# Sharing the softmax normalisation of the latent attention loop between the Scalar and Vector engines

A Trainium2 kernel in raw Bass, reviewed for correctness before it was run.

## The reference

~~~python
import jax, jax.numpy as jnp
from jax import lax
import numpy as np
D_MODEL = 2048
BATCH = 1
SEQ = 256
DEPTH = 2
GRID_W = 64
CTX_LEN = 256
N_MIXERS = 2
N_HEADS = 16
N_KV_HEADS = 4
HEAD_DIM = D_MODEL // N_HEADS
KV_GROUP = N_HEADS // N_KV_HEADS
KV_DIM = N_KV_HEADS * HEAD_DIM
QKV_DIM = D_MODEL + 2 * KV_DIM
ROPE_THETA = 10000.0
Q_BLOCK = 128
N_FOURIER_GROUPS = 8
FOURIER_GROUP_DIM = D_MODEL // N_FOURIER_GROUPS
D_FF = 4 * D_MODEL
N_MOD = 6
EPS = 1e-6
N_ATTN_LAYERS = (DEPTH + N_MIXERS - 1) // N_MIXERS
N_FOURIER_LAYERS = DEPTH // N_MIXERS
kernel_name = "hybrid_gqa_fourier_dit_block"
def rms_norm(x, g):
    xf = x.astype(jnp.float32)
    y = xf * lax.rsqrt(jnp.mean(xf * xf, axis=-1, keepdims=True) + EPS)
    return (y * g.astype(jnp.float32)).astype(x.dtype)
def modulate(h, shift, scale):
    return h * (1 + scale) + shift
def axial_rope_angles(n_tokens):
    rows = n_tokens // GRID_W
    row = jnp.broadcast_to(jnp.arange(rows)[:, None], (rows, GRID_W)).reshape(-1)
    col = jnp.broadcast_to(jnp.arange(GRID_W)[None, :], (rows, GRID_W)).reshape(-1)
    n_freq = HEAD_DIM // 4
    inv_freq = ROPE_THETA ** (-jnp.arange(n_freq, dtype=jnp.float32) / n_freq)
    ang = jnp.concatenate([row.astype(jnp.float32)[:, None] * inv_freq,
                           col.astype(jnp.float32)[:, None] * inv_freq], axis=-1)
    return jnp.cos(ang), jnp.sin(ang)
def apply_rope(x, cos, sin):
    xp = x.astype(jnp.float32).reshape(x.shape[:-1] + (HEAD_DIM // 2, 2))
    x0, x1 = xp[..., 0], xp[..., 1]
    c = cos[None, :, None, :]
    s = sin[None, :, None, :]
    out = jnp.stack([x0 * c - x1 * s, x0 * s + x1 * c], axis=-1)
    return out.reshape(x.shape).astype(x.dtype)
def project_kv(h, w_kv, k_gain):
    b, n, _ = h.shape
    kv = h @ w_kv
    k, v = jnp.split(kv, 2, axis=-1)
    k = rms_norm(k.reshape(b, n, N_KV_HEADS, HEAD_DIM), k_gain)
    v = v.reshape(b, n, N_KV_HEADS, HEAD_DIM)
    return k, v
def project_qkv(h, w_qkv, q_gain, k_gain):
    b, n, _ = h.shape
    q = rms_norm((h @ w_qkv[:, :D_MODEL]).reshape(b, n, N_HEADS, HEAD_DIM), q_gain)
    k, v = project_kv(h, w_qkv[:, D_MODEL:], k_gain)
    return q, k, v
def latent_attention(q_lat, k_lat, v_lat, k_ctx, v_ctx):
    b, s = q_lat.shape[:2]
    n_blocks = s // Q_BLOCK
    qb = jnp.moveaxis(q_lat.reshape(b, n_blocks, Q_BLOCK, N_KV_HEADS, KV_GROUP, HEAD_DIM), 1, 0)
    scale = HEAD_DIM ** -0.5
    def one_block(q):
        logits = jnp.concatenate([
            jnp.einsum('bqkgd,bskd->bkgqs', q, k_lat),
            jnp.einsum('bqkgd,bskd->bkgqs', q, k_ctx)], axis=-1).astype(jnp.float32) * scale
        p = jax.nn.softmax(logits, axis=-1).astype(v_lat.dtype)
        return (jnp.einsum('bkgqs,bskd->bqkgd', p[..., :s], v_lat)
                + jnp.einsum('bkgqs,bskd->bqkgd', p[..., s:], v_ctx))
    o = lax.map(one_block, qb)
    return jnp.moveaxis(o, 0, 1).reshape(b, s, D_MODEL)
def context_attention(q_ctx, k_ctx, v_ctx):
    b, l = q_ctx.shape[:2]
    q = q_ctx.reshape(b, l, N_KV_HEADS, KV_GROUP, HEAD_DIM)
    logits = jnp.einsum('bqkgd,bskd->bkgqs', q, k_ctx).astype(jnp.float32) * (HEAD_DIM ** -0.5)
    p = jax.nn.softmax(logits, axis=-1).astype(v_ctx.dtype)
    return jnp.einsum('bkgqs,bskd->bqkgd', p, v_ctx).reshape(b, l, D_MODEL)
def fourier_mix(h, w_o):
    b, n, _ = h.shape
    hg = h.astype(jnp.float32).reshape(b, n, N_FOURIER_GROUPS, FOURIER_GROUP_DIM)
    y = jnp.fft.fftn(hg, axes=(1, 3), norm="ortho").real
    return y.reshape(b, n, D_MODEL).astype(h.dtype) @ w_o
def sq_relu_mlp(h, w1, w2):
    return jnp.square(jax.nn.relu(h @ w1)) @ w2
def setup_inputs(seed: int = 0) -> dict:
    key = jax.random.key(seed)
    ks = jax.random.split(key, 16)
    f32 = jnp.float32
    def normal(k, shape, std):
        return jax.random.normal(k, shape, f32) * std
    return {
        "x": normal(ks[0], (BATCH, SEQ, D_MODEL), 1.0),
        "c": normal(ks[1], (BATCH, D_MODEL), 1.0),
        "ctx": normal(ks[2], (BATCH, CTX_LEN, D_MODEL), 1.0),
        "c_ctx": normal(ks[3], (D_MODEL,), 1.0),
        "ada_w": normal(ks[4], (DEPTH, D_MODEL, N_MOD * D_MODEL), 0.02),
        "ada_b": normal(ks[5], (DEPTH, N_MOD * D_MODEL), 0.05),
        "norm_mix_g": 1.0 + normal(ks[6], (DEPTH, D_MODEL), 0.02),
        "norm_mlp_g": 1.0 + normal(ks[7], (DEPTH, D_MODEL), 0.02),
        "attn_w_qkv": normal(ks[8], (N_ATTN_LAYERS, D_MODEL, QKV_DIM), D_MODEL ** -0.5),
        "attn_q_norm_g": 1.0 + normal(ks[9], (N_ATTN_LAYERS, HEAD_DIM), 0.02),
        "attn_k_norm_g": 1.0 + normal(ks[10], (N_ATTN_LAYERS, HEAD_DIM), 0.02),
        "attn_w_o": normal(ks[11], (N_ATTN_LAYERS, D_MODEL, D_MODEL), D_MODEL ** -0.5),
        "fourier_w_o": normal(ks[12], (N_FOURIER_LAYERS, D_MODEL, D_MODEL), D_MODEL ** -0.5),
        "mlp_w1": normal(ks[13], (DEPTH, D_MODEL, D_FF), D_MODEL ** -0.5),
        "mlp_w2": normal(ks[14], (DEPTH, D_FF, D_MODEL), D_FF ** -0.5),
        "final_norm_g": 1.0 + normal(ks[15], (D_MODEL,), 0.02),
    }
def reference(x, c, ctx, c_ctx, ada_w, ada_b, norm_mix_g, norm_mlp_g, attn_w_qkv, attn_q_norm_g,
              attn_k_norm_g, attn_w_o, fourier_w_o, mlp_w1, mlp_w2, final_norm_g):
    cos, sin = axial_rope_angles(x.shape[1])
    silu_c = jax.nn.silu(c)
    silu_cc = jax.nn.silu(c_ctx)
    for i in range(DEPTH):
        mixer = i % N_MIXERS
        j = i // N_MIXERS
        ctx_read_later = any(l % N_MIXERS == 0 for l in range(i + 1, DEPTH))
        mod_lat = (silu_c @ ada_w[i] + ada_b[i])[:, None, :]
        sh1, sc1, g1, sh2, sc2, g2 = jnp.split(mod_lat, N_MOD, axis=-1)
        mod_ctx = silu_cc @ ada_w[i] + ada_b[i]
        csh1, csc1, cg1, csh2, csc2, cg2 = jnp.split(mod_ctx, N_MOD, axis=-1)
        h_lat = modulate(rms_norm(x, norm_mix_g[i]), sh1, sc1)
        if mixer == 0 or ctx_read_later:
            h_ctx = modulate(rms_norm(ctx, norm_mix_g[i]), csh1, csc1)
        if mixer == 0:
            q_l, k_l, v_l = project_qkv(h_lat, attn_w_qkv[j], attn_q_norm_g[j], attn_k_norm_g[j])
            q_l = apply_rope(q_l, cos, sin)
            k_l = apply_rope(k_l, cos, sin)
            if ctx_read_later:
                q_c, k_c, v_c = project_qkv(h_ctx, attn_w_qkv[j], attn_q_norm_g[j], attn_k_norm_g[j])
                o_ctx = context_attention(q_c, k_c, v_c) @ attn_w_o[j]
            else:
                k_c, v_c = project_kv(h_ctx, attn_w_qkv[j][:, D_MODEL:], attn_k_norm_g[j])
            o_lat = latent_attention(q_l, k_l, v_l, k_c, v_c) @ attn_w_o[j]
        else:
            o_lat = fourier_mix(h_lat, fourier_w_o[j])
            if ctx_read_later:
                o_ctx = fourier_mix(h_ctx, fourier_w_o[j])
        x = x + g1 * o_lat
        x = x + g2 * sq_relu_mlp(modulate(rms_norm(x, norm_mlp_g[i]), sh2, sc2), mlp_w1[i], mlp_w2[i])
        if ctx_read_later:
            ctx = ctx + cg1 * o_ctx
            ctx = ctx + cg2 * sq_relu_mlp(modulate(rms_norm(ctx, norm_mlp_g[i]), csh2, csc2),
                                          mlp_w1[i], mlp_w2[i])
    return rms_norm(x, final_norm_g)
_drawn_inputs = setup_inputs
def setup_inputs(seed=0):
    import zlib
    import numpy as np
    out = dict(_drawn_inputs(seed))
    spreads = {}
    factors = {'norm_mix_g': 8.0,
     'norm_mlp_g': 2.786,
     'attn_q_norm_g': 8.0,
     'attn_k_norm_g': 8.0,
     'final_norm_g': 2.774}
    for name, (base, spread) in spreads.items():
        noise = np.random.default_rng([zlib.crc32(name.encode()), seed]).standard_normal(out[name].shape)
        drawn = base * np.exp(spread * noise) if base else spread * noise
        out[name] = __import__('jax').numpy.asarray(drawn.astype(out[name].dtype))
    for name, factor in factors.items():
        out[name] = (out[name] * factor).astype(out[name].dtype)
    return out
~~~

## The kernel before

This version passed the check below.

Parts that the change does not touch are left out, as marked.

~~~python
from contextlib import ExitStack
import numpy as np
import concourse.bass as bass
from concourse import mybir
F32 = mybir.dt.float32
F32R = mybir.dt.float32r
ALU = mybir.AluOpType
ACT = mybir.ActivationFunctionType
AX_X = mybir.AxisListType.X
P = 128
D = 2048
KT = D // P
T = 256
HEADS, KV_HEADS, HD = 16, 4, 128
D_FF = 8192
FT = D_FF // P
GRID_W = 64
EPS = 1e-6
ROOT_D = float(D) ** 0.5
ROOT_HD = float(HD) ** 0.5
SCALE = float(HD) ** -0.5
NC = 1024
RAW = 3
SPLIT = 4
LOOKAHEAD = 4
QKV = 48
P_WO = (24, 168)
P_UP = (40, 184)
P_DOWN = (104, 248)
SUMS = [(0, 2), (0, 3), (0, 4), (1, 0), (0, 5), (1, 1), (1, 2), (1, 3), (1, 4), (1, 5)]
ROWS = {0: 0, 4: 1, 6: 2, 9: 3}
COLS = {3: 0, 5: 1, 7: 2, 8: 3}
LAID = {3: 6, 5: 7, 7: 8, 8: 9}
FOURIER_STEPS = (1, 3, 4, 6, 7, 11, 13, 15, 19, 21, 23)
UP_STEPS = {0: (3, 4, 5), 1: (9,)}
ADA_AFTER = (1, 2, 4, 5, 7, 8, 10, 11)
# ... lines 37 to 41 left out
    return {42: 3, 82: 4, 122: 5} if l == 0 else {106: 9}
def picks(l):
    return {45: 3, 125: 5} if l == 0 else {}
def products_before(p):
    g, i = p // 6, p % 6
    return 16 * g + ((0, 2, 4, 6, 8, 12) if g < 3 else (0, 4, 8, 10, 12, 14))[i]
def column_block(p):
    return p % 6 if p < 18 else (4, 5, 0, 1, 2, 3)[p - 18]
def product_at(r):
    p = max(p for p in range(24) if products_before(p) <= r)
    return p, column_block(p), r - products_before(p)
def product_bank(r):
    return r % 6 if r < 48 else (0, 1, 3, 4, 5, 0, 1, 3, 4, 5, 0, 1, 3, 0, 1, 3)[r - 48]
def bank_before(r):
    return max(m for m in range(r) if product_bank(m) == product_bank(r))
def start_slot(n):
    return n if n < 7 else (n - 7) % 3
def vector_slot(i):
    if i < 8:
        return (7, 3)[i % 2]
    if 16 <= i < 48:
        return early_slot(i - 16)
    return i % 2
def early_slot(j):
    return (4, 5, 7, 2, 7, 2, 10, 10)[j] if j < 8 else (0, 8, 1, 9)[j % 4] if j < 16 else (8, 0, 9, 1)[j % 4]
EARLY_TENSOR = ((0, 1, 2, 3, 4, 5, 6, 7, 8, 10, 12, 14), (17, 19, 21, 23, 25, 27, 29, 31))
EARLY_VECTOR = ((9, 11, 13, 15), (16, 18, 20, 22, 24, 26, 28, 30))
def before_early(j):
    return max(p for p in range(j) if early_slot(p) == early_slot(j))
def tensor_count(j):
    return 32 + sum(p <= j for p in EARLY_TENSOR[0] + EARLY_TENSOR[1]) + (j >= KT)
def folded(v):
    return 32 + sum(len(EARLY_TENSOR[w]) + 1 for w in range(v))
def vector_halves(j):
    return 2 * sum(p <= j for p in EARLY_VECTOR[0] + EARLY_VECTOR[1])
def start_count(n):
    return sum(start_slot(m) == start_slot(n) for m in range(n + 1))
def vector_count(i):
    return sum(start_slot(m) == vector_slot(i) for m in range(32)) + sum(vector_slot(m) == vector_slot(i) for m in range(i + 1))
def summed_before(i):
    return i if i < 16 else i - 32
BLOCKED = (0, 2)
HEADS_AT = (1, 3, 7, 9, 11, 13)
ROTATE_AT = (0, 2, 5, 7, 9, 11)
SQUARES_AT = (0, 2, 3, 5)
WOVEN_SPLITS = (4, 8, 11, 12, 16, 21, 22, 25, 29, 33, 36)
WO_BANKS = (0, 1, 4, 5, 6, 7, 0, 1)
def ops_at(q):
    return tuple((j, 1) for j in range(8)) if q in BLOCKED else ((0, 2), (2, 2), (4, 2), (6, 1), (7, 1))
def ops_before(q):
    return sum(len(ops_at(p)) for p in range(q))
def full_before(q):
    return sum(4 if p in BLOCKED else 7 for p in range(q))
def row_count(v, b):
    return 4 * ROWS[v] + b + 1
def row_full(v):
    return row_count(v, 3)
V_C, V_CC, V_MIX, V_MLP = 0, 16, 32, 64
N_MISC = 96
def layer_block(nc, x, c, ctx_in, c_ctx, ada_w, ada_b, norm_mix_g, norm_mlp_g, w_qkv, q_g, k_g, w_o,
                fourier_w, w1, w2, final_g, ident_in, rope_in, dft_in, out):
    stack = ExitStack()
    base = [(nc.sbuf_base + 31) // 32 * 32]
    def place(name, shape, dt, at):
        return nc.alloc_sbuf_tensor_at(name, shape, dt, offset=at)
    def sb(name, shape, dt=F32):
        at = base[0]
        base[0] += (int(np.prod(shape[1:])) * 4 + 31) // 32 * 32
        return place(name, shape, dt, at)
    x_tm = sb("x_tm", [P, 2, D])
    hh_at = base[0]
    hh = sb("hh", [P, KT, 2, T], F32R)
    xT = place("xT", [P, KT, 2, T], F32, hh_at)[:, :, 1, :]
    h_hi, h_lo = hh[:, :, 0, :], hh[:, :, 1, :]
    shared = base[0]
    base[0] += 65536
    raw = sb("raw", [P, RAW, 2, NC])
    w_hi = sb("w_hi", [P, SPLIT, NC], F32R)
    w_lo = sb("w_lo", [P, SPLIT, NC], F32R)
    ada_raw_at = base[0]
    ada_raw = sb("ada_raw", [P, 2, D])
    ada_sum_at = base[0]
    ada_sum = sb("ada_sum", [P, D])
    g_row = sb("g_row", [P, D])
    ident = sb("ident", [P, P])
# ... lines 127 to 169 left out
    probT = place("probT", [P, 2, 4, T], F32, shared + 24576)
    prob = place("prob", [P, 3, 2 * T], F32, shared + 32768)
    nmax = place("nmax", [P, 32, 4], F32, shared + 38912)
    sum_down = place("sum_down", [P, D], F32, shared + 36864)
    def sum_of(v):
# ... lines 175 to 184 left out
    later_lo = place("later_lo", [P, 2, NC], F32R, ada_raw_at + 8192)
    gated = place("gated", [P, 2, 1024], F32, shared)
    junk = place("junk", [P, 1024], F32, shared + 45056)
    late_row = place("late_row", [P, D], F32, shared + 8192)
    y_rows = place("y_rows", [P, 2, D], F32, shared + 16384)
    hT = place("hT", [P, 4, 2, T], F32, shared + 36864)
    xn = place("xn", [P, 2, D], F32, shared + 49152)
    ps = stack.enter_context(nc.psum_tensor("ps", [P, 8, 512], F32))
    def sem(name):
        return stack.enter_context(nc.semaphore(name))
    raw_in = [sem(f"raw_in{i}") for i in range(RAW)]
    ada_in = [sem(f"ada_in{i}") for i in range(11)]
    c_in = sem("c_in")
    small_in = sem("small_in")
    x_in = sem("x_in")
    ctx_rows_in = sem("ctx_rows_in")
    rope_in_sem = sem("rope_in_sem")
    dft_in_sem = sem("dft_in_sem")
    ones_set = sem("ones_set")
    silu_zero = sem("silu_zero")
    c_T = sem("c_T")
    pick_ready = sem("pick_ready")
    c_ready = sem("c_ready")
    ada_mm = sem("ada_mm")
    rows_copied = sem("rows_copied")
    col_mm = sem("col_mm")
    prod_done = sem("prod_done")
    acc_out = sem("acc_out")
    acc_add = sem("acc_add")
    xs_done = sem("xs_done")
    xss_ready = sem("xss_ready")
    xroot_ready = sem("xroot_ready")
    xn_made = sem("xn_made")
    x_T = sem("x_T")
    x_T_out = sem("x_T_out")
    ctx_T = sem("ctx_T")
    ctx_T_out = sem("ctx_T_out")
    tab_ready = sem("tab_ready")
    turn_done = sem("turn_done")
    head_sq_done = sem("head_sq_done")
    k_root = sem("k_root")
    q_root = sem("q_root")
    epi_done = sem("epi_done")
    head_T = sem("head_T")
    head_T_out = sem("head_T_out")
    col_T = sem("col_T")
    rows_T = sem("rows_T")
    early_ready = sem("early_ready")
    early_used = sem("early_used")
    row_T = sem("row_T")
    row_ready = sem("row_ready")
    bias_in = sem("bias_in")
    biased = sem("biased")
    hi_ready = sem("hi_ready")
    lo_ready = sem("lo_ready")
    slice_done = sem("slice_done")
    ada_used = sem("ada_used")
    mod_ready = sem("mod_ready")
    vec_T = sem("vec_T")
    vec_ready = sem("vec_ready")
    sig_ready = sem("sig_ready")
    silu_ready = sem("silu_ready")
    start_mods = sem("start_mods")
    a_ready = sem("a_ready")
    eps_set = sem("eps_set")
    mod_done = sem("mod_done")
    hhi_ready = sem("hhi_ready")
    h_ready = sem("h_ready")
    dve_step = sem("dve_step")
    score_ready = sem("score_ready")
    max_ready = sem("max_ready")
    exp_ready = sem("exp_ready")
    prob_ready = sem("prob_ready")
    probT_ready = sem("probT_ready")
    probT_out = sem("probT_out")
    pv_ready = sem("pv_ready")
    o_hi_ready = sem("o_hi_ready")
    o_ready = sem("o_ready")
    bank_full = sem("bank_full")
    gated_ready = sem("gated_ready")
    x_blk = sem("x_blk")
    sq_done = sem("sq_done")
    ss_ready = sem("ss_ready")
    root_ready = sem("root_ready")
    xn_ready = sem("xn_ready")
# ... lines 270 to 422 left out
    def _(act):
        def split_hi(s):
# ... lines 425 to 435 left out
            elif s >= SPLIT:
                act.wait_ge(prod_done, products_before((s - SPLIT) // 2 + 1) if s < QKV + 2 else 64)
            act.activation(w_slot(s)[0], raw[:, piece % RAW, s % 2, :], ACT.Copy).then_inc(hi_ready, 1)
        def accumulator(cb, tt):
            return (k_acc[:, tt, :], v_acc[:, tt, :])[cb - 4] if cb >= 4 else q_acc[:, tt, 512 * cb:512 * (cb + 1)]
# ... lines 441 to 470 left out
        for i in range(8):
            act.wait_ge(x_T, i + 1)
            act.activation(xT[:, 2 * i:2 * i + 2, :], ps[:, i % 4, :].rearrange("p (a t) -> p a t", a=2),
                           ACT.Copy).then_inc(x_T_out, 1)
        def rows_out(g):
            act.wait_ge(ada_mm, 8 * g + 8)
            if g:
                act.wait_ge(col_mm, g)
            act.activation(ada_rows[:, :], ps[:, 6 + g % 2, :], ACT.Copy).then_inc(rows_copied, 1)
        def shape(g, n):
            src, dst, shift = ((xT, h_hi, mod_col), (ctxT, hc_hi, modc_col))[n]
# ... lines 482 to 484 left out
            for kt in range(4 * g, 4 * g + 4):
                act.activation(src[:, kt, :], src[:, kt, :], ACT.Identity, bias=shift[:, kt:kt + 1],
                               scale=a_col[:, n, kt:kt + 1]).then_inc(mod_done, 1)
            act.wait_ge(mod_done, 4 * (2 * g + n + 1))
            act.activation(dst[:, 4 * g:4 * g + 4, :], src[:, 4 * g:4 * g + 4, :], ACT.Copy).then_inc(hhi_ready, 1)
        def first_copy(r):
            p, cb, tt = product_at(r)
            act.wait_ge(prod_done, r + 1)
            act.activation(accumulator(cb, tt), ps[:, product_bank(r), :], ACT.Copy).then_inc(acc_out, 1)
        def head_squares(tile, src, sums):
            for h in range(4):
# ... lines 496 to 514 left out
        def heads_out(i, bank):
# ... lines 516 to 519 left out
            else:
                b, tt = (i - 4) // 2, i % 2
                dst = qT[:, 4 * b:4 * b + 4, tt * P:(tt + 1) * P]
            act.activation(dst, src, ACT.Copy).then_inc(head_T_out, 1)
        rows_out(0)
        shape(0, 0)
# ... lines 526 to 556 left out
                heads_out(0, 6)
                heads_out(1, 7)
            if p == 21:
                q_squares(0, 0)
                q_squares(0, 1)
                q_roots(0, 1)
                heads_out(2, 6)
                heads_out(3, 7)
        split_hi(46)
        split_hi(47)
        act.wait_ge(ada_mm, tensor_count(1))
        heads_out(4, 6)
        q_squares(1, 0)
        q_squares(1, 1)
        q_roots(1, 1)
        heads_out(5, 7)
        def row_out(i, blocks, bank0):
            row = ada_sum if i == 6 else g_row
            for b in blocks:
                act.wait_ge(row_T, row_full(6) if i == 6 else row_count(i, b))
                act.activation(row[:, 512 * b:512 * (b + 1)], ps[:, bank0 + b, :], ACT.Copy).then_inc(row_ready, 1)
        def rows_early(v):
            act.wait_ge(ada_mm, folded(v))
            if v == 2:
                act.wait_ge(col_mm, 5)
            act.activation(ada_rows[:, :], ps[:, 2, :], ACT.Copy).then_inc(rows_copied, 1)
        for n in range(38):
            if n < 32:
                h, tt = n // 2, n % 2
                act.wait_ge(max_ready, n + 1)
                if n >= 3:
                    act.wait_ge(probT_ready, n - 2)
                act.activation(prob[:, n % 3, :], ps[:, 4 + n % 2, :], ACT.Exp, bias=nmax[:, n, 1:2],
                               scale=q_rs[:, h, tt:tt + 1], accum_out=nmax[:, n, 2:3]).then_inc(exp_ready, 1)
            if n >= 5 and n % 2 == 1 and n < 37:
                h = (n - 5) // 2
                act.wait_ge(pv_ready, h + 1)
                if h == 0:
                    act.wait_ge(ada_mm, tensor_count(5))
                if h == 12:
                    act.wait_ge(ada_mm, folded(1))
                act.activation(h_hi[:, h, :], ps[:, 7, 0:T], ACT.Copy).then_inc(o_hi_ready, 1)
            m = n - 2
            if 0 <= m < 32:
                h, tt = m // 2, m % 2
                act.wait_ge(probT_ready, m + 1)
                if h >= 2:
                    act.wait_ge(pv_ready, h - 1)
                act.activation(probT[:, h % 2, :, tt * P:(tt + 1) * P],
                               ps[:, turned_bank(m), :].rearrange("p (s q) -> p s q", s=4), ACT.Copy).then_inc(probT_out, 1)
            if n in HEADS_AT:
                heads_out(6 + HEADS_AT.index(n), 7)
            if n + 1 in WOVEN_SPLITS:
                split_hi(QKV + WOVEN_SPLITS.index(n + 1))
            if n == 22:
                rows_early(1)
            if n in (16, 18, 20, 22):
                row_out(0, ((n - 16) // 2,), 7 - (n - 16) // 2)
            if n in SQUARES_AT:
                q_squares(2 + SQUARES_AT.index(n) // 2, SQUARES_AT.index(n) % 2)
            if n == 13:
                q_roots(2, 2)
            if n == 4:
                act.wait_ge(ada_mm, tensor_count(5))
                act.dma_start(g_row[0:1, :], ada_b[0:1, 2 * D:3 * D]).then_inc(bias_in, 16)
        split_hi(59)
        def square_banks(q, j, n):
            tt, nb, bank = bank_at(q, j)
            op, base = ops_at(q).index((j, n)), ops_before(q)
            act.wait_ge(x_blk, 8 * q + j + n)
            if q in BLOCKED:
                if base + op >= 2:
                    act.wait_ge(sq_done, base + max(op - 1, 0))
                part, at = nb, 512 * (op % 2)
            else:
                act.wait_ge(sq_done, base + min(op, 3))
                part, at = op - 2 * tt, 512 * (j % 2) if n == 1 else 0
            act.activation(junk[:, at:at + 512 * n], x_tm[:, tt, 512 * nb:512 * (nb + n)], ACT.Square,
                           accum_out=ss[:, 4 * tt + part:4 * tt + part + 1]).then_inc(sq_done, 1)
        def root_of(q, tt):
            act.wait_ge(ss_ready, 2 * q + tt + 1)
            act.activation(rstd[:, tt, 1:2], rstd[:, tt, 0:1], ACT.Sqrt, bias=eps_col[:, 2:3],
                           scale=1.0 / D).then_inc(root_ready, 1)
        def modulate(q, i, bank, shift, gained):
            act.wait_ge(xT_ready, 8 * q + i + 1)
# ... lines 642 to 645 left out
            for k in range(2):
                kt = 2 * i + k
                act.activation(hT[:, i % 4, k, :], ps[:, bank, k * T:(k + 1) * T], ACT.Identity, bias=shift[:, kt:kt + 1],
                               scale=a_col[:, q + 2, kt:kt + 1]).then_inc(hT_ready, 1)
        def scaled(tt, blocks):
            act.wait_ge(inverted, tt + 1)
            for b in blocks:
                cols = slice(512 * b, 512 * (b + 1))
                act.activation(y_rows[:, tt, cols], y_rows[:, tt, cols], ACT.Copy, scale=rstd[:, tt, 1:2]).then_inc(fin_act, 1)
        def stage_end(q, next_first):
            if q not in BLOCKED:
# ... lines 657 to 659 left out
                if q == 1:
                    act.wait_ge(rows_T, LAID[7] - 5)
                    act.activation(ada_rows[:, :], ps[:, 7, :], ACT.Copy).then_inc(rows_copied, 1)
                if q == 3:
                    scaled(0, range(4))
                square_banks(q, 4, 2)
                square_banks(q, 6, 1)
            else:
                if q == 2:
                    act.wait_ge(rows_T, LAID[8] - 5)
                    act.activation(ada_rows[:, :], ps[:, 2, :], ACT.Copy).then_inc(rows_copied, 1)
                square_banks(q, 6, 1)
                root_of(q, 0)
# ... lines 673 to 681 left out
        for l in range(2):
            if l == 1:
# ... lines 684 to 687 left out
                for g in range(9):
                    if g < 8:
                        for nt in range(2):
                            act.wait_ge(z_mm, 2 * g + nt + 1)
                            if g >= 2:
                                act.wait_ge(y_mm, g - 1)
                            act.activation(z_hi[:, g % 2, nt], z_bank(g, nt), ACT.Copy).then_inc(zhi_ready, 1)
                    if g + 2 < 8:
                        modulate(1, g + 2, 6 + g % 2, shift, 10)
                    if g >= 1:
                        act.wait_ge(y_mm, g)
                        act.activation(h_hi[:, 2 * g - 2:2 * g, :], ps[:, 4 + (g - 1) % 2, :].rearrange("p (a t) -> p a t", a=2),
                                       ACT.Copy, scale=1.0 / T).then_inc(yhi_ready, 1)
                    if 2 <= g < 6:
                        split_hi(2 * P_WO[1] + g - 2)
# ... lines 703 to 724 left out
            def b_half(blk):
                bank0 = 4 * (blk % 2)
                rows = u[:, 4 * blk:4 * blk + 4, :]
                act.wait_ge(slice_done, 2 * P_UP[l] - QKV + 8 * (blk + 1))
                act.activation(rows, ps[:, bank0:bank0 + 4, T:2 * T], ACT.Copy).then_inc(b_out, 1)
            def relu_square(blk):
                rows = u[:, 4 * blk:4 * blk + 4, :]
# ... lines 732 to 735 left out
            for s in range(128):
# ... lines 737 to 749 left out
                if s in turns(l) and turns(l)[s] in LAID:
                    v = turns(l)[s]
                    act.wait_ge(rows_T, LAID[v] - 5)
                    act.activation(ada_rows[:, :], ps[:, 4 * ((blk + 1) % 2), :], ACT.Copy).then_inc(rows_copied, 1)
                if s in turns(l) and turns(l)[s] in ROWS:
                    row_out(turns(l)[s], range(4), 4 * ((blk + 1) % 2))
            first = 2 * P_DOWN[l]
            def u_hi(i):
# ... lines 758 to 761 left out
                slot = 2 * (i % 8)
                act.activation(h_hi[:, slot:slot + 2, :], u[:, 2 * i:2 * i + 2, :], ACT.Copy).then_inc(uhi_ready, 1)
            act.wait_ge(u_ready, 16 * l + 15)
            for i in range(3):
# ... lines 766 to 772 left out
            for s in range(124):
# ... lines 774 to 781 left out
                if l == 0 and s == 104:
                    act.wait_ge(dft_in_sem, 16)
                    act.activation(dft_hi[:, :, :], dft[:, :, :], ACT.Copy).then_inc(dft_hi_ready, 1)
                if l == 0 and s == 44:
                    act.wait_ge(ulo_ready, 8)
                    act.dma_start(late_row[0:1, :], ada_b[1:2, 2 * D:3 * D]).then_inc(bias_in, 16)
                if l == 1 and s == 80:
                    act.wait_ge(ulo_ready, 32 + 8)
                    act.dma_start(late_row[:, :], final_g.partition_broadcast(P)).then_inc(fin_in, 16)
            stage_end(2 * l + 1, None)
    @block.vector
    def _(dve):
# ... lines 794 to 797 left out
        def ada_step(v, t):
# ... lines 799 to 817 left out
            if t == 0:
                ins = nc.vector.tensor_scalar(sum_of(v)[:, :], ring(slot), col, None, ALU.mult)
            else:
                ins = nc.vector.scalar_tensor_tensor(sum_of(v)[:, :], ring(slot), col, sum_of(v)[:, :],
                                                     ALU.mult, ALU.add)
            ins.then_inc(ada_used, 1)
        def add_bias(v, row):
# ... lines 825 to 838 left out
        def gain_tm(q, g0, col, v):
# ... lines 840 to 843 left out
            nc.vector.scalar_tensor_tensor(a_col[:, q + 2, :], mod_col[:, col:col + 16], 1.0, misc[:, g0:g0 + KT], ALU.add,
                                           ALU.mult).then_inc(a_ready, 1)
        steps = [0]
        def step(ins):
            ins.then_inc(dve_step, 1)
            steps[0] += 1
# ... lines 850 to 865 left out
        nc.vector.tensor_tensor(silu[:, :, 0:2], misc[:, 0:32].rearrange("p (a t) -> p t a", a=2),
                                sig[:, :].rearrange("p (a t) -> p t a", a=2), ALU.mult).then_inc(silu_ready, 1)
        def total_in(st):
            dve.wait_ge(xs_done, 4 * st + 4)
            nc.vector.tensor_reduce(rst_in[:, st, 0:1], ss_in[:, 4 * st:4 * st + 4], AX_X, ALU.add).then_inc(xss_ready, 1)
        def normed_in(st):
            src, dst = (x_tm, xn_in) if st < 2 else (c_rows, c_rows)
            dve.wait_ge(xroot_ready, st + 1)
            step(nc.vector.reciprocal(rst_in[:, st, 1:2], rst_in[:, st, 1:2]))
            for b in range(2):
                cols = slice(1024 * b, 1024 * (b + 1))
                nc.vector.tensor_scalar(dst[:, st % 2, cols], src[:, st % 2, cols], rst_in[:, st, 1:2], ROOT_D,
                                        ALU.mult, ALU.mult).then_inc(xn_made, 1)
        def take_mods(g):
            dve.wait_ge(col_mm, g + 1)
# ... lines 881 to 889 left out
            for v, dst in enumerate((mod_col, modc_col)):
                nc.vector.scalar_tensor_tensor(a_col[:, v, 4 * g:4 * g + 4], dst[:, 16 + 4 * g:20 + 4 * g], 1.0,
                                               misc[:, V_MIX + 4 * g:V_MIX + 4 * g + 4], ALU.add, ALU.mult).then_inc(a_ready, 1)
        def lower(g, n):
            src, hi, lo = ((xT, h_hi, h_lo), (ctxT, hc_hi, hc_lo))[n]
# ... lines 895 to 902 left out
        def tables():
            dve.wait_ge(rope_in_sem, 48)
            for qk in range(2):
                g = gains[:, qk:qk + 1, :]
                nc.vector.tensor_tensor(tab[:, qk, 0], rope[:, 0], g.to_broadcast([P, 2, HD]), ALU.mult).then_inc(tab_ready, 1)
                pair = g.rearrange("p a (i e) -> p a i e", e=2)
                sin = rope[:, 1].rearrange("p t (i e) -> p t i e", e=2)
                dst = tab[:, qk, 1].rearrange("p t (i e) -> p t i e", e=2)
                for e in range(2):
                    nc.vector.tensor_tensor(dst[:, :, :, e], sin[:, :, :, e], pair[:, :, :, 1 - e].to_broadcast([P, 2, HD // 2]),
                                            ALU.mult).then_inc(tab_ready, 1)
            dve.wait_ge(tab_ready, 6)
        def rotate(flat, qk, tt, slot):
# ... lines 916 to 919 left out
            for e in range(2):
                nc.vector.tensor_tensor(out[:, :, :, e], pairs[:, :, :, 1 - e], sin[:, :, :, e].to_broadcast([P, 4, HD // 2]),
                                        ALU.mult).then_inc(turn_done, 1)
            rotated[0] += 2
            dve.wait_ge(turn_done, rotated[0])
            step(nc.vector.tensor_tensor(src, src, tab[:, qk, 0, tt:tt + 1, :].to_broadcast([P, 4, HD]), ALU.mult))
            return nc.vector.tensor_tensor(flat, flat, turned[:, slot, :], ALU.add)
        rotated = [0]
        def k_epilogue(tt):
            if tt == 0:
                dve.wait_ge(k_root, 1)
                step(nc.vector.reciprocal(k_rs[:, :, :], k_rs[:, :, :]))
                step(nc.vector.tensor_scalar(k_rs[:, :, :], k_rs[:, :, :], ROOT_HD, None, ALU.mult))
            flat = k_acc[:, tt, :]
            k4 = flat.rearrange("p (h d) -> p h d", h=4)
            if tt < 2:
                step(rotate(flat, 1, tt, tt))
            else:
                step(nc.vector.tensor_tensor(k4, k4, gains[:, 1:2, :].to_broadcast([P, 4, HD]), ALU.mult))
            nc.vector.tensor_tensor(k4, k4, k_rs[:, tt, :].unsqueeze(2).to_broadcast([P, 4, HD]), ALU.mult).then_inc(epi_done, 1)
        def q_epilogue(b, tt):
            if b >= 2:
                dve.wait_ge(head_sq_done, 4 * (5 + 2 * b + tt))
            elif tt == 0:
                dve.wait_ge(q_root, b + 1)
                step(nc.vector.reciprocal(q_rs[:, 4 * b:4 * b + 4, :], q_rs[:, 4 * b:4 * b + 4, :]))
            if b or tt:
                dve.wait_ge(epi_done, 3 + 2 * b + tt)
# ... lines 948 to 994 left out
                if g < 3 and r % 16 == 12:
                    take_mods(g + 1)
                if g < 3 and r % 16 == 13:
                    lower(g + 1, 0)
                if g < 3 and r % 16 == 15:
                    lower(g + 1, 1)
        q_epilogue(0, 1)
        add_product(60)
        split_lo(46)
        split_lo(47)
        def early_sum(j, half):
            slot, v = vector_slot(16 + j), j // KT
            cols = slice(1024 * half, 1024 * (half + 1))
            dst, col = (spare[7], ada_sum)[v][:, cols], silu[:, j % KT, 0:1]
            dve.wait_ge(ada_in[slot], 16 * vector_count(16 + j))
            first = j == EARLY_VECTOR[v][0]
            if first and v == 0:
                dve.wait_ge(ada_mm, tensor_count(7))
            elif first:
                dve.wait_ge(row_T, row_full(0))
            if first:
                ins = nc.vector.tensor_scalar(dst, ring(slot)[:, cols], col, None, ALU.mult)
            else:
                dve.wait_ge(early_used, vector_halves(j) - 2)
                ins = nc.vector.scalar_tensor_tensor(dst, ring(slot)[:, cols], col, dst, ALU.mult, ALU.add)
            ins.then_inc(early_used, 1)
        def take_early(v):
            dve.wait_ge(col_mm, 4 + v)
            cols = slice(48 + 16 * (v - 1), 64 + 16 * (v - 1))
            nc.vector.tensor_tensor(mod_col[:, cols].rearrange("p (j f) -> p j f", j=4),
                                    ps[:, 2, 0:16].rearrange("p (f j) -> p j f", j=4),
                                    bias_col[:, cols].rearrange("p (j f) -> p j f", j=4), ALU.add).then_inc(early_ready, 1)
        for n in range(38):
            if n < 32:
                h, tt = n // 2, n % 2
                dve.wait_ge(score_ready, n + 1)
                step(nc.vector.tensor_reduce(nmax[:, n, 0:1], ps[:, 4 + n % 2, :], AX_X, ALU.max))
                nc.vector.scalar_tensor_tensor(nmax[:, n, 1:2], nmax[:, n, 0:1], -1.0, q_rs[:, h, tt:tt + 1], ALU.mult,
                                               ALU.mult).then_inc(max_ready, 1)
            m = n - 1
            if 0 <= m < 32:
                dve.wait_ge(exp_ready, m + 1)
                step(nc.vector.reciprocal(nmax[:, m, 3:4], nmax[:, m, 2:3]))
                nc.vector.tensor_scalar(prob[:, m % 3, :], prob[:, m % 3, :], nmax[:, m, 3:4], None, ALU.mult).then_inc(prob_ready, 1)
            if n in (1, 2, 4):
                add_product(60 + (1, 2, 3)[n // 2])
            if n in WOVEN_SPLITS:
                split_lo(QKV + WOVEN_SPLITS.index(n))
            if n in ROTATE_AT:
                q_epilogue(1 + ROTATE_AT.index(n) // 2, ROTATE_AT.index(n) % 2)
            if n >= 5 and n % 2 == 1 and n < 37:
                h = (n - 5) // 2
                dve.wait_ge(o_hi_ready, h + 1)
                nc.vector.tensor_tensor(h_lo[:, h, :], ps[:, 7, 0:T], h_hi[:, h, :].bitcast(F32), ALU.subtract).then_inc(o_ready, 1)
            if n in (0, 1, 3, 6, 10):
                ada_step(0, 11 + (0, 1, 3, 6, 10).index(n))
            if n == 15:
                dve.wait_ge(q_root, 3)
                step(nc.vector.reciprocal(q_rs[:, 8:16, :], q_rs[:, 8:16, :]))
            if n == 14:
                add_bias(0, g_row)
            if n == 24:
                take_early(1)
            if 13 <= n < 21 or 23 <= n < 37:
                early_sum((9 if n < 21 else 6) + (n - 13) // 2 * 2, (n - 13) % 2)
        split_lo(59)
        def gate_banks(q, j, n):
            tt, nb, bank = bank_at(q, j)
            cols = slice(512 * nb, 512 * (nb + n))
            last, op = j + n - 1, ops_at(q).index((j, n))
            if q in BLOCKED and tt == 0:
                dve.wait_ge(bank_full, full_before(q) + j // 2 + 1)
            elif q in BLOCKED:
                dve.wait_ge(slice_done, 2 * P_WO[q // 2] - QKV + 8 * (j // 2 + 1))
            elif last < 7:
                dve.wait_ge(bank_full, full_before(q) + last + 1)
            else:
                dve.wait_ge(slice_done, (2 * P_WO[1] + 32 if q == 2 else 2 * P_DOWN[q // 2] + 128) - QKV)
            if j == 0:
                dve.wait_ge(row_ready, row_full((0, 4, 6, 9)[q]))
            buf = gated[:, op % 2, 0:512 * n]
            nc.vector.tensor_tensor(buf.rearrange("p (a t) -> p a t", a=n), ps[:, bank:bank + n, :],
                                    (ada_sum if q == 2 else g_row)[:, cols].rearrange("p (a t) -> p a t", a=n), ALU.mult).then_inc(gated_ready, 1)
            dve.wait_ge(gated_ready, ops_before(q) + op + 1)
            nc.vector.tensor_tensor(x_tm[:, tt, cols], x_tm[:, tt, cols], buf, ALU.add).then_inc(x_blk, n)
        def total(q, tt):
# ... lines 1081 to 1083 left out
        def invert(q, tt):
            dve.wait_ge(root_ready, 2 * q + tt + 1)
            ins = nc.vector.reciprocal(rstd[:, tt, 1:2], rstd[:, tt, 1:2])
            if q == 3:
                ins.then_inc(inverted, 1)
                dve.wait_ge(inverted, tt + 1)
            else:
                step(ins)
        def normed(q, tt, b):
            cols = slice(512 * b, 512 * (b + 1))
            nc.vector.tensor_scalar(xn[:, tt, cols], x_tm[:, tt, cols], rstd[:, tt, 1:2], None, ALU.mult).then_inc(xn_ready, 1)
        def h_split(q, i):
            c0 = 8 * q + i
# ... lines 1097 to 1099 left out
            nc.vector.tensor_tensor(h_lo[:, 2 * i:2 * i + 2, :], hT[:, i % 4], h_hi[:, 2 * i:2 * i + 2, :].bitcast(F32),
                                    ALU.subtract).then_inc(hl_ready, 1)
        def stage_end(q, next_first, middle=None):
            if q in BLOCKED:
                gate_banks(q, 6, 1)
# ... lines 1105 to 1145 left out
            else:
                dve.wait_ge(weighted, 5)
                for b in range(2):
                    cols = slice(512 * b, 512 * (b + 1))
                    nc.vector.tensor_scalar(y_rows[:, 1, cols], y_rows[:, 1, cols], rstd[:, 1, 1:2], None,
                                            ALU.mult).then_inc(fin_dve, 1)
        def weigh(tt, b, n):
            cols = slice(512 * b, 512 * (b + n))
            if (tt, b) == (0, 0):
                dve.wait_ge(fin_in, 16)
            dve.wait_ge(x_blk, 8 * 3 + 4 * tt + b + n)
            nc.vector.tensor_tensor(y_rows[:, tt, cols], x_tm[:, tt, cols], late_row[:, cols], ALU.mult).then_inc(weighted, 1)
        for l in range(2):
            if l == 1:
                h_split(1, 0)
                h_split(1, 1)
                for g in range(9):
# ... lines 1163 to 1169 left out
                    if g >= 1:
                        dve.wait_ge(yhi_ready, g)
                        nc.vector.scalar_tensor_tensor(h_lo[:, 2 * g - 2:2 * g, :],
                                                       ps[:, 4 + (g - 1) % 2, :].rearrange("p (a t) -> p a t", a=2), 1.0 / T,
                                                       h_hi[:, 2 * g - 2:2 * g, :].bitcast(F32),
                                                       ALU.mult, ALU.subtract).then_inc(y_ready, 1)
                    if 2 <= g < 6:
                        split_lo(2 * P_WO[1] + g - 2)
# ... lines 1178 to 1202 left out
            def scales():
                take_col(v, 2)
                gain_tm(2, V_MLP + KT, 160, 8)
            stage_end(q, 2 * P_UP[l], scales if l else None)
            first = 2 * P_UP[l]
            h_split(q, 0)
# ... lines 1209 to 1247 left out
            for s in range(124):
# ... lines 1249 to 1259 left out
                if l == 0 and s >= 75 and (s - 75) * 16 // 41 > (s - 76) * 16 // 41 and (s - 75) * 16 // 41 < KT:
                    ada_step(7, (s - 75) * 16 // 41)
            stage_end(2 * l + 1, None)
    @block.tensor
    def _(pe):
# ... lines 1265 to 1417 left out
        def rows_last(first, tt, nb):
# ... lines 1419 to 1422 left out
            ins.then_inc(*((slice_done, 4) if tt == 1 and nb == 3 else (bank_full, 1)))
        def turn_x(q, tt, i, bank, wait_bank=None):
            pe.wait_ge(xn_ready, 8 * min(q, 2) + 4 * tt + i // 2 + 1)
            for k in range(2):
# ... lines 1427 to 1515 left out
        for n in range(38):
# ... lines 1517 to 1540 left out
            if 0 <= m < 32:
                pe.wait_ge(prob_ready, m + 1)
                if m >= 5:
                    pe.wait_ge(probT_out, m - 1)
# ... lines 1545 to 1548 left out
                for st in range(4):
                    ins = nc.tensor.transpose(ps[:, turned_bank(m), st * P:(st + 1) * P], prob[:, m % 3, st * P:(st + 1) * P], ident[:, :])
                ins.then_inc(probT_ready, 1)
            if n in (15, 17, 19, 21):
# ... lines 1553 to 1574 left out
        for l in range(2):
# ... lines 1576 to 1665 left out
            for blk in range(16):
# ... lines 1667 to 1673 left out
                for p in range(8):
# ... lines 1675 to 1679 left out
                    t = turns(l).get(8 * blk + p)
                    if t is not None:
                        pe.wait_ge(ab_ready, 16 * l + blk)
                        if t in ROWS:
# ... lines 1684 to 1722 left out
_INS = ["x", "c", "ctx", "c_ctx", "ada_w", "ada_b", "norm_mix_g", "norm_mlp_g", "attn_w_qkv", "attn_q_norm_g",
        "attn_k_norm_g", "attn_w_o", "fourier_w_o", "mlp_w1", "mlp_w2", "final_norm_g"]
def kernel(**inputs):
# ... lines 1726 to 1731 left out
    for name in _INS:
# ... lines 1733 to 1738 left out
        args.append(nc.dram_tensor(f"in_{name}", a.shape, _mybir.dt.from_np(a.dtype), kind="ExternalInput").ap())
    for name, a in zip(("ident", "rope", "dft"), constants()):
        arrays[f"const_{name}"] = a
        args.append(nc.dram_tensor(f"const_{name}", a.shape, _mybir.dt.from_np(a.dtype), kind="ExternalInput").ap())
    args.append(nc.dram_tensor("out_0", (1, T, D), _mybir.dt.float32, kind="ExternalOutput").ap())
# ... lines 1744 to 1747 left out
~~~

## The change

In the woven attention loop the Vector engine took the reciprocal of each row sum and also multiplied the 512-column probability tile by it. The change hands that multiply to the Scalar engine for the first `SCALED = 13` tiles, as an in-place `ACT.Copy` with a per-partition scale, while the Vector engine is loaded with q epilogues and ada steps. A new semaphore, `inverse_ready`, tells the Scalar engine that the reciprocal is written. Later tiles keep the old Vector path, and the Tensor engine still waits on `prob_ready` before each transpose.

~~~diff
--- before.py
+++ after.py
@@ -80,8 +80,9 @@
     return sum(start_slot(m) == vector_slot(i) for m in range(32)) + sum(vector_slot(m) == vector_slot(i) for m in range(i + 1))
 def summed_before(i):
     return i if i < 16 else i - 32
 BLOCKED = (0, 2)
+SCALED = 13
 HEADS_AT = (1, 3, 7, 9, 11, 13)
 ROTATE_AT = (0, 2, 5, 7, 9, 11)
 SQUARES_AT = (0, 2, 3, 5)
 WOVEN_SPLITS = (4, 8, 11, 12, 16, 21, 22, 25, 29, 33, 36)
@@ -223,8 +224,9 @@
     turn_done = sem("turn_done")
     head_sq_done = sem("head_sq_done")
     k_root = sem("k_root")
     q_root = sem("q_root")
+    inverse_ready = sem("inverse_ready")
     epi_done = sem("epi_done")
     head_T = sem("head_T")
     head_T_out = sem("head_T_out")
     col_T = sem("col_T")
@@ -595,8 +597,12 @@
                     act.wait_ge(ada_mm, tensor_count(5))
                 if h == 12:
                     act.wait_ge(ada_mm, folded(1))
                 act.activation(h_hi[:, h, :], ps[:, 7, 0:T], ACT.Copy).then_inc(o_hi_ready, 1)
+            if 1 <= n <= SCALED:
+                act.wait_ge(inverse_ready, n)
+                act.activation(prob[:, (n - 1) % 3, :], prob[:, (n - 1) % 3, :], ACT.Copy,
+                               scale=nmax[:, n - 1, 3:4]).then_inc(prob_ready, 1)
             m = n - 2
             if 0 <= m < 32:
                 h, tt = m // 2, m % 2
                 act.wait_ge(probT_ready, m + 1)
@@ -1033,10 +1039,13 @@
                                                ALU.mult).then_inc(max_ready, 1)
             m = n - 1
             if 0 <= m < 32:
                 dve.wait_ge(exp_ready, m + 1)
-                step(nc.vector.reciprocal(nmax[:, m, 3:4], nmax[:, m, 2:3]))
-                nc.vector.tensor_scalar(prob[:, m % 3, :], prob[:, m % 3, :], nmax[:, m, 3:4], None, ALU.mult).then_inc(prob_ready, 1)
+                if m < SCALED:
+                    nc.vector.reciprocal(nmax[:, m, 3:4], nmax[:, m, 2:3]).then_inc(inverse_ready, 1)
+                else:
+                    step(nc.vector.reciprocal(nmax[:, m, 3:4], nmax[:, m, 2:3]))
+                    nc.vector.tensor_scalar(prob[:, m % 3, :], prob[:, m % 3, :], nmax[:, m, 3:4], None, ALU.mult).then_inc(prob_ready, 1)
             if n in (1, 2, 4):
                 add_product(60 + (1, 2, 3)[n // 2])
             if n in WOVEN_SPLITS:
                 split_lo(QKV + WOVEN_SPLITS.index(n))
~~~

## The check

The check is the build for the chip, then a run in the instruction-level simulator with its race detector on. The run must end, and the outputs must be finite and agree with the reference within bounds. The ways it can end:

A. it passes
B. a data race: two accesses to the same memory (SBUF, PSUM or DRAM) that nothing orders, a PSUM bank conflict among them
C. a semaphore race: a wait that different increments can meet, or an increment or clear that is not ordered with a wait and can change what the wait sees
D. deadlock or hang: instructions wait on each other for ever, whether the build finds the cycle, the simulator stops, or the run times out
E. NaN or inf turns up in an output or on the way
F. wrong values: finite, but they differ from the reference by more than the check allows
G. a read of memory that was never written or still holds another tile's data, or an access out of bounds
H. the build refuses the kernel: no space, an operand or instruction that the hardware rules do not allow, or a check of the builder such as low-precision accumulation
I. the chip stops the program with an error

## The review, before the run

Several Tensor lines of this loop are not shown, so the order there is inferred where noted.

**Counts.** The Scalar engine scales for `1 <= n <= SCALED`, which is tiles m = 0..12. The Vector engine takes the new branch for `m < SCALED`, also 0..12. `inverse_ready` reaches n when tile n-1 has its reciprocal, and the wait is `act.wait_ge(inverse_ready, n)`. `prob_ready` gets 13 increments from Scalar and 19 from Vector, 32 in all.

**Data of the scaled tiles.**
- Exp of tile n-1 and its scaling run on one engine. They are joined through `exp_ready`, the reciprocal and `inverse_ready`, so the in-place read is safe.
- `nmax[:, n - 1, 3:4]` is written before `inverse_ready` rises.
- Slot reuse is guarded by `act.wait_ge(probT_ready, n - 2)`: exp n overwrites tile n-3 after its transpose.
- Dropping a `step` changes a running count kept in `steps[0]` and takes out Vector's own wait for the reciprocal; the multiply that needed it is now on Scalar, behind `inverse_ready`.

**Operands and numerics.** `ACT.Copy` with a `[P,1]` scale, in place, is already used in `scaled`. The product is the same fp32 multiply. `nmax` starts at 38912, just past the three `prob` slots (32768 + 6144).

**Deadlock.** `prob_ready` for tile n-1 now follows exp n and, on odd n from 5, the wait on `pv_ready`.
- PV of head h must therefore precede the transpose of tile 2h+4 on the Tensor engine. PV h needs only tiles up to 2h+1, so this is likely.
- The Vector reciprocal of tile n-1 precedes its own wait on `o_hi_ready` in trip n, so no cycle forms there.
- The waits of trips 4 and 5 on `tensor_count(5)` need the early ada matmuls to come before the transpose of tile 4. That is plausible, but those lines are hidden.

**Handover of `prob_ready`, the least trusted place.** Increment 13 belongs to Scalar (tile 12) and increment 14 to Vector (tile 13).
- Scalar trip 13 runs exp 13 (`exp_ready` = 14), then waits on `pv_ready` 5, copies `h_hi`, waits on `inverse_ready` 13, and only then scales tile 12.
- Vector trip 14 waits on `score_ready` 15 and `exp_ready` 14, then scales tile 13 and increments `prob_ready`.
- `exp_ready` 14 comes from the instruction ahead of the tile-12 scaling, so it does not cover it.
- Vector trip 13 also waits on `o_hi_ready` 5, which is again one Scalar instruction too early.
- No `dve.wait_ge(prob_ready, SCALED)` guards the switch.

The remaining path is through the Tensor engine: score 14 would have to come after the transpose of tile 12, which waits for `prob_ready` 13. The three `prob` slots speak against that. If score n always followed the transpose of n-2, exp n would find only tile n-1 live and two slots would be enough. Three slots and the explicit wait for tile n-3 suggest that score n is issued before the transpose of n-2. Then score 14 precedes the transpose of tile 12, and nothing orders the two increments.

In that case the Tensor wait `pe.wait_ge(prob_ready, m + 1)` for m = 12 can be met by twelve Scalar increments plus Vector's one for tile 13, while slot 0 is still being scaled. In simulated time Scalar probably wins, because Vector still has half an `early_sum`, a 512-wide max and a reciprocal to do. The values would then be right, but a detector that goes by ordering would object. The other producer pairs visible here use separate semaphores (`acc_out`/`acc_add`, `fin_act`/`fin_dve`); this one is shared.

**If it passes,** the hidden Tensor order puts the transpose of tile 12 before score 14.

Chances: A 27%, B 3%, C 61%, D 6%, E 0%, F 1%, G 1%, H 1%, I 0%.

Forecast: C.

## The result

The version failed with a semaphore race.

~~~text
SemaphoreRace: PE (I-8902) waits for semaphore $175 prob_ready >= 13, which can be met by Activation (I-1712) (incremented it to 13) and also by DVE (I-4769) (incremented it to 14): on hardware the wait may pass after either.
~~~

## The repair

A later version passed the same check. Against the failing version:

~~~diff
--- before.py
+++ after.py
@@ -220,18 +220,19 @@
     x_T_out = sem("x_T_out")
     ctx_T = sem("ctx_T")
     ctx_T_out = sem("ctx_T_out")
     tab_ready = sem("tab_ready")
     turn_done = sem("turn_done")
     head_sq_done = sem("head_sq_done")
     k_root = sem("k_root")
     q_root = sem("q_root")
     inverse_ready = sem("inverse_ready")
+    scaled_ready = sem("scaled_ready")
     epi_done = sem("epi_done")
     head_T = sem("head_T")
     head_T_out = sem("head_T_out")
     col_T = sem("col_T")
     rows_T = sem("rows_T")
     early_ready = sem("early_ready")
     early_used = sem("early_used")
     row_T = sem("row_T")
     row_ready = sem("row_ready")
@@ -595,19 +596,19 @@
                 act.wait_ge(pv_ready, h + 1)
                 if h == 0:
                     act.wait_ge(ada_mm, tensor_count(5))
                 if h == 12:
                     act.wait_ge(ada_mm, folded(1))
                 act.activation(h_hi[:, h, :], ps[:, 7, 0:T], ACT.Copy).then_inc(o_hi_ready, 1)
             if 1 <= n <= SCALED:
                 act.wait_ge(inverse_ready, n)
                 act.activation(prob[:, (n - 1) % 3, :], prob[:, (n - 1) % 3, :], ACT.Copy,
-                               scale=nmax[:, n - 1, 3:4]).then_inc(prob_ready, 1)
+                               scale=nmax[:, n - 1, 3:4]).then_inc(scaled_ready, 1)
             m = n - 2
             if 0 <= m < 32:
                 h, tt = m // 2, m % 2
                 act.wait_ge(probT_ready, m + 1)
                 if h >= 2:
                     act.wait_ge(pv_ready, h - 1)
                 act.activation(probT[:, h % 2, :, tt * P:(tt + 1) * P],
                                ps[:, turned_bank(m), :].rearrange("p (s q) -> p s q", s=4), ACT.Copy).then_inc(probT_out, 1)
             if n in HEADS_AT:
@@ -1542,19 +1543,22 @@
                 early_piece(n - 3)
             if n == 21:
                 early_fold(1)
             if n == 23:
                 early_cols(1)
             if n >= 25 and n % 2:
                 early_piece(n - 8)
             m = n - 1
             if 0 <= m < 32:
-                pe.wait_ge(prob_ready, m + 1)
+                if m < SCALED:
+                    pe.wait_ge(scaled_ready, m + 1)
+                else:
+                    pe.wait_ge(prob_ready, m + 1 - SCALED)
                 if m >= 5:
                     pe.wait_ge(probT_out, m - 1)
                 elif m >= 1:
                     pe.wait_ge(probT_out, m)
                 else:
                     pe.wait_ge(head_T_out, 5)
                 for st in range(4):
                     ins = nc.tensor.transpose(ps[:, turned_bank(m), st * P:(st + 1) * P], prob[:, m % 3, st * P:(st + 1) * P], ident[:, :])
                 ins.then_inc(probT_ready, 1)
~~~

## Which parts matter

Each of these was run through the same check:

- only the part of the repair at lines 229 to 229 (from `epi_done = sem("epi_done")`) of the failing version: failed with a semaphore race, as before
- the repair without its part at lines 604 to 604 (from `scale=nmax[:, n - 1, 3:4]).then_inc(prob_ready, 1)`) of the failing version: deadlocked ("DeadlockException: Deadlock detected! / simulate(): machine quiescent with 13 timeline(s) still parked — deadlock: /   core 0 I-1564: parked on SemWait { wait: SyncWait { sync_type: semaphore, id: 147, ant_name: Some("head_T"), wait_mode: sem_ge_imm, wait_value: Some(7), wait_reg: None }, receive_overhead_ns: 8 }")
- the repair without its part at lines 1551 to 1551 (from `pe.wait_ge(prob_ready, m + 1)`) of the failing version: deadlocked ("DeadlockException: Deadlock detected! / simulate(): machine quiescent with 13 timeline(s) still parked — deadlock: /   core 0 I-1564: parked on SemWait { wait: SyncWait { sync_type: semaphore, id: 147, ant_name: Some("head_T"), wait_mode: sem_ge_imm, wait_value: Some(7), wait_reg: None }, receive_overhead_ns: 8 }")

## Why

**The fault.** After the change, `prob_ready` has two producers. The Scalar engine increments it for tiles 0 to 12, under `if 1 <= n <= SCALED:`. The Vector engine increments it for tiles 13 to 31, in the `else` branch of `if m < SCALED:`. The Tensor engine still counts one sequence with `pe.wait_ge(prob_ready, m + 1)`.

The handover is the weak point.
- The wait for 13 belongs to tile m = 12, which the Tensor engine reaches in trip n = 13.
- The thirteenth increment should be Scalar's scaling of tile 12, in Scalar trip 13.
- The fourteenth is Vector's multiply of tile 13, in Vector trip 14.

These are the three parties in the message: the wait for 13, Activation taking the count to 13, and DVE taking it to 14.

**Why the printed waits do not order the two increments.** Before the multiply of tile 13, Vector waits for `exp_ready` 14. Scalar raises that at exp 13, the first step of its trip 13. After exp 13 Scalar still copies `h_hi`, waits for `inverse_ready` 13, and only then scales tile 12. Vector's wait for `o_hi_ready` 5 in its trip 13 is met by the `h_hi` copy, which also comes before the scaling. So twelve Scalar increments plus Vector's one make 13 while tile 12 may still be unscaled. In the simulated run Activation came first, as the counts in the message show. The objection is to the missing order.

**What the repair does.** Scalar's scaling now increments `scaled_ready`. The Tensor engine waits on `scaled_ready` for m < 13 and on `prob_ready` with `m + 1 - SCALED` for later tiles. Each semaphore then has one producer, whose increments come in its own program order. Tile 12's wait can be met only by tile 12's scaling, and tile 13's wait becomes `prob_ready` >= 1. This cures the race: the wait again stands for the data that the transpose reads.

**Which lines matter.**
- The declaration of `scaled_ready` alone leaves the race as it was.
- Without the Scalar part, the Tensor engine in trip 1 (m = 0) waits for `scaled_ready` 1, and no line raises it. That run deadlocked.
- Without the Tensor part, the Tensor engine in trip 1 waits for `prob_ready` 1. Vector's first increment is for tile 13 and needs `exp_ready` 14. Scalar cannot get there, because its trip 2 waits for `probT_ready` 1, which the Tensor engine raises only after its own wait. That run deadlocked too.

So all three parts are needed together. The reciprocal branch, `inverse_ready` and the `ACT.Copy` with its scale stay as they were and are not the fault.

**Not settled.** The place where the Tensor engine issues the scores is left out. Vector's multiply of tile 13 also comes after waits for `score_ready` 15 and, through `early_sum` in trip 13, for an `ada_in` count and for `ada_mm` at `tensor_count(7)`; the lines that raise these are left out as well. The message implies that none of them follows the tile-12 wait, or that the checker gives such a path no credit. The wait on `head_T` printed for both deadlocks is one of 13 parked timelines, and its place in the code is not shown. A Vector wait for `prob_ready` 13 before tile 13 might also serve; not run.

## On a chip

It can do harm on a chip if Vector's increment for tile 13 lands before Scalar has finished tile 12: the transpose would read slot 0 unscaled or partly scaled, giving finite wrong values. This rests on the code, on the tool's "on hardware the wait may pass after either", and on the Trainium skill's architecture overview ("The Big Picture"), which says that engines run in parallel and synchronise only through semaphores. How likely that timing is was not shown; the simulated run had Scalar first.

## The review in hindsight

The review was right, in letter and in place. The deciding step was to stop at the switch from one producer to the other and ask what each wait covers: "`exp_ready` 14 comes from the instruction ahead of the tile-12 scaling, so it does not cover it." It then closed the second route through `o_hi_ready` 5 in the same way, and counted "twelve Scalar increments plus Vector's one", which is the case that the tool reports. It also expected Scalar to win in simulated time, which agrees with the counts 13 and 14 in the message.

One link it could not close, whether score 14 follows the transpose of tile 12, it inferred from the three `prob` slots and the explicit wait for tile n-3. It did not mention the waits on `ada_in` and `ada_mm` in Vector's trip 13. The tool's verdict agrees with that inference, but the Tensor lines that would prove it are left out, so it remains an inference. Its deadlock suspicions about the moved scaling did not come true: the repaired version keeps the scaling at the same place in Scalar's program and passes.

## What to carry to other kernels

When part of a loop's work moves to another engine, look at the first iteration after the switch. If both engines increment one semaphore and the consumer waits for each count in turn, the new producer's first increment must be ordered after the old producer's last one, or a wait can count the wrong one. A wait on an earlier step of the old producer does not cover its later step, even in the same trip. One semaphore per producer, with the consumer's counts rebased, passed here; changing only the producer or only the consumer deadlocked.
